# A change to a kernel

A Trainium2 kernel in raw Bass. Each change is traced through the code before it is run; then its result is given, and at the end why.

## The inputs

From the reference program:

~~~python
D_MODEL = 1024
BATCH = 1
SEQ = 1024
DEPTH = 1
ATT_HEADS = 8
HEAD_DIM = 64
D_ATT = ATT_HEADS * HEAD_DIM
Q_BLOCK = 128
ATT_SCALE = HEAD_DIM ** -0.5
FORGET_BIAS_MEAN = 2.0
D_CONV = 256
CONV_WIDTH = 31
POOL_WINDOWS = (2, 4, 8, 16)
N_POOL = len(POOL_WINDOWS)
POOL_GROUP = 64
D_POOL = N_POOL * POOL_GROUP
D_MIX = D_ATT + D_CONV + D_POOL
D_IN = 3 * D_ATT + ATT_HEADS + 2 * D_CONV + D_POOL
D_FF = 2816
FFN_CONV_WIDTH = 3
EPS = 1e-6
NEG = -1e30
DEPTH_2 = 2
CHUNK = 64
N_A_LAYERS = DEPTH_2 // 2
N_B_LAYERS = DEPTH_2 - N_A_LAYERS
RET_HEADS = 8
RET_QK_DIM = D_MODEL // RET_HEADS
RET_V_DIM = 2 * RET_QK_DIM
RET_QK_WIDTH = RET_HEADS * RET_QK_DIM
RET_WIDTH = RET_HEADS * RET_V_DIM
RET_IN_WIDTH = 2 * RET_QK_WIDTH + 2 * RET_WIDTH
DIFF_HEADS = 8
DIFF_HEAD_DIM = D_MODEL // (2 * DIFF_HEADS)
DIFF_V_DIM = 2 * DIFF_HEAD_DIM
DIFF_QK_WIDTH = DIFF_HEADS * 2 * DIFF_HEAD_DIM
DIFF_WIDTH = DIFF_HEADS * DIFF_V_DIM
DIFF_IN_WIDTH = DIFF_QK_WIDTH + DIFF_WIDTH
def setup_inputs(seed=0):
    out = dict(first_inputs(seed))
    for name, value in second_inputs(seed + 1).items():
        if name != "x":
            out[name + "_2"] = value
    return out
def setup_inputs(seed=0):
    import zlib
    import numpy as np
    out = dict(_drawn_inputs(seed))
    spreads = {}
    factors = {'q_norm_g': 7.245,
     'k_norm_g': 6.254,
     'conv_ln_g': 4.063,
     'conv_ln_b': 3.712,
     'post_norm_2': 2.973,
     'kv_norm_2': 3.611,
     'lam_q2_2': 24.224,
     'lam_k2_2': 200.0,
     'sub_norm_b_2': 105.061,
     'lam_k1_2': 3.436}
    for name, (base, spread) in spreads.items():
        noise = np.random.default_rng([zlib.crc32(name.encode()), seed]).standard_normal(out[name].shape)
        drawn = base * np.exp(spread * noise) if base else spread * noise
        out[name] = __import__('jax').numpy.asarray(drawn.astype(out[name].dtype))
    for name, factor in factors.items():
        out[name] = (out[name] * factor).astype(out[name].dtype)
    return out
~~~

## The kernel

This version passes the check below. Parts that the changes do not touch are left out, as marked.

~~~python
from contextlib import ExitStack
import math
import numpy as np
import concourse.bass as bass
from concourse import mybir
from concourse.alu_op_type import AluOpType as ALU
F32 = mybir.dt.float32
F32R = mybir.dt.float32r
BF16 = mybir.dt.bfloat16
ACT = mybir.ActivationFunctionType
AX = mybir.AxisListType.X
P = 128
S = 1024
D = 1024
KT = D // P
NB = S // P
HALF = 512
# ... lines 18 to 22 left out
FF_TILES = 22
RET_HEADS = 8
DIFF_HEADS = 8
LAMBDA_INIT = 0.8 - 0.6 * math.exp(-0.3 * 1)
UNIT = 2048
LN_EXP = "natural_log_exp_and_others"
# ... lines 29 to 44 left out
U_MIX = 0
U_ATT = 4
U_WO = U_ATT + 2 * ATT_PAIRS
U_FFN = U_WO + 4
# ... lines 49 to 54 left out
NU = U_WOB + 4
def build(nc, io, counts, stop=None):
    made = {"pe": {}, "act": {}, "dve": {}}
    with ExitStack() as ctx:
# ... lines 59 to 67 left out
        A = at("A", [P, KT, S], F32, 0)
        HH = at("HH", [P, KT, S], F32R, 32 * K)
        HL = at("HL", [P, KT, S], F32R, 64 * K)
        XR = at("XR", [P, KT, S], F32, 32 * K)
        RAW = at("RAW", [P, UNIT], F32, 96 * K)
        rbx = at("rbx", [P, S], F32, 104 * K)
        xr7 = at("xr7", [P, S], F32, 108 * K)
        WH = [at(f"WH{n}", [P, UNIT], F32R, (112 + 8 * n) * K) for n in range(2)]
        WL = [at(f"WL{n}", [P, UNIT], F32R, (128 + 8 * n) * K) for n in range(2)]
# ... lines 77 to 84 left out
        bs = small_at("bs", [P, NB, 6], F32)
# ... lines 86 to 88 left out
        ones = small_at("ones", [P, P], F32)
# ... lines 90 to 96 left out
        def work(name, shape, dt, off):
            return at(name, shape, dt, W0 + off)
        def ps(name, cols):
            return ctx.enter_context(nc.psum_tensor(name, [P, cols], F32))
        PB = [ps("PB0", 1024), ps("PB1", 1024)]
        TBB, OBB = ps("TBB", 1024), ps("OBB", 1024)
        TB = [TBB[:, 0:HALF], TBB[:, HALF:1024]]
        OB = [OBB[:, 0:HALF], OBB[:, HALF:1024]]
        def sem(name):
            return ctx.enter_context(nc.semaphore(name))
        pe_done, act_done, dve_done = sem("pe_done"), sem("act_done"), sem("dve_done")
        raw_full = [sem("raw_full0"), sem("raw_full1")]
        hi_full = [sem("hi_full0"), sem("hi_full1")]
        gain_in = sem("gain_in")
        gain_out = sem("gain_out")
        unit_split = sem("unit_split")
        unit_begun = sem("unit_begun")
        loaded = sem("loaded")
        x_in = [sem(f"x_in{n}") for n in range(4)]
# ... lines 116 to 121 stand in the diff
        pooled = sem("pooled")
        swapped = sem("swapped")
        swapped_first = [sem(f"swapped_first{n}") for n in range(4)]
        cleared = sem("cleared")
        ffn_sums = sem("ffn_sums")
# ... lines 127 to 129 left out
        def p_(name, n=0, m=None):
            a, k = PAR[name]
            return par[:, a + n:a + n + (k - n if m is None else m)]
        class Engine:
            def __init__(self, e, who):
                self.e, self.who, self.total = e, who, 0
                self.phase = None
                self.fresh = False
            def start(self, phase, after=None):
                self.close()
                self.phase, self.base, self.names, self.iters = phase, self.total, {}, 1
                self.tiles_of = after
                if after:
                    return
                ends = [counts.get(other, {}).get(phase, (1,))[0] for other in ("pe", "act", "dve")]
                if ends[0]:
                    self.e.wait_ge(pe_done, ends[0])
                if ends[1]:
                    self.e.wait_ge(act_done, ends[1])
                if ends[2]:
                    self.e.wait_ge(dve_done, ends[2])
            def close(self):
                if self.phase is not None:
                    per = len(self.names)
# ... lines 154 to 156 left out
            def mark(self, name):
                assert name not in self.names, name
                self.names[name] = len(self.names) + 1
                return 1
        def at_mark(x, other, name, i=None):
            got = counts.get(other, {}).get(x.phase)
            if got is None:
                return 1
            base, per, names = got
            return base + names[name] if i is None else i * per + (base + names[name])
        def done_in(other, phase, name):
            got = counts.get(other, {}).get(phase)
            return got[0] + got[2][name] if got else 1
        def tile_ready(pe, k):
            got = counts.get("dve", {}).get(pe.tiles_of)
            return got[0] + got[2][f"lo{k}"] if got else 1
        def at_last(x, other, name, i):
# ... lines 174 to 176 left out
            base, per, names = got
            assert base + names[name] > per, (x.phase, name)
            return i * per + (base + names[name] - per)
        def mm3(pe, out, wh, wl, xh, xl, start, stop):
            first = pe.e.matmul(out, wh, xh, start=start, stop=False)
            pe.e.matmul(out, wh, xl, start=False, stop=False)
            return pe.e.matmul(out, wl, xh, start=False, stop=stop), first
        def unit(pe, n, i=None, per=0):
            pe.e.wait_ge(unit_split, n + 1 if i is None else i * per + (n + 1))
            pe.fresh = True
# ... lines 187 to 193 stand in the diff
                                ALU.subtract).then_inc(unit_split, 1)
        def dense(pe, out, slot, tile, xh, xl, name, nk=KT, koff=0, kstride=P, toff=1024,
                  woff=0, start=True, stop=True):
            last = None
            for h in range(2):
                for k in range(nk):
                    if pe.tiles_of and h == 0:
                        pe.e.wait_ge(dve_done, tile_ready(pe, k))
                    c = woff + tile * toff + k * kstride
                    last, first = mm3(pe, out[:, h * HALF:(h + 1) * HALF],
                                      WH[slot][:, c:c + P], WL[slot][:, c:c + P],
                                      xh[:, koff + k, h * HALF:(h + 1) * HALF],
                                      xl[:, koff + k, h * HALF:(h + 1) * HALF],
                                      start and k == 0, stop and k == nk - 1)
                    if pe.fresh:
                        first.then_inc(unit_begun, 1)
                        pe.fresh = False
            pe.tiles_of = None
            if name:
                last.then_inc(pe_done, pe.mark(name))
        def dense_unit(pe, outs, slot, xh, xl, names, order=range(KT), each=None, begun=False, step=None):
            order = list(order)
            for k in order:
                if pe.tiles_of:
                    pe.e.wait_ge(dve_done, tile_ready(pe, k))
                for tile in range(2):
                    for h in range(2):
                        c = tile * 1024 + k * P
                        last, first = mm3(pe, outs[tile][:, h * HALF:(h + 1) * HALF],
                                          WH[slot][:, c:c + P], WL[slot][:, c:c + P],
                                          xh[:, k, h * HALF:(h + 1) * HALF],
                                          xl[:, k, h * HALF:(h + 1) * HALF],
                                          k == order[0] and not begun, k == order[-1])
                        if pe.fresh:
                            first.then_inc(unit_begun, 1)
                            pe.fresh = False
                        if k == order[-1] and names[tile][h]:
                            last.then_inc(pe_done, pe.mark(names[tile][h]))
                        elif step and (tile, h) == ((0, 1) if k == order[-1] else (1, 1)):
                            last.then_inc(pe_done, pe.mark(step(k)))
                if each:
                    each(k)
            pe.tiles_of = None
        def warm(pe, bank, n, cols=HALF):
            for _ in range(n):
                pe.e.matmul(bank[:, 0:cols], c_("ident"), con[:, 0:cols], start=True, stop=True,
                            skip_group_check=True)
        def halves(pe, out, w, x, name, start=True, stop=True):
            for h in range(2):
                mm = pe.e.matmul(out[:, h * HALF:(h + 1) * HALF], w, x[:, h * HALF:(h + 1) * HALF],
                                 start=start, stop=stop)
            if name:
                mm.then_inc(pe_done, pe.mark(name))
        sqn = work("sqn", [P, 4, S], F32, 0)
# ... lines 248 to 311 stand in the diff
                                             ALU.subtract).then_inc(dve_done, dve.mark(f"lo{k}"))
# ... lines 313 to 331 stand in the diff
                act.e.wait_ge(dve_done, at_mark(act, "dve", f"acc{k - 3}"))
            act.e.activation(buf[:, 1 + (k - 1) % 3 if k else 0, :], A[:, k, :], ACT.Square).then_inc(
                act_done, act.mark(f"sq{k}"))
        def sum_dve(dve, k, buf=sqn):
            dve.e.wait_ge(act_done, at_mark(dve, "act", f"sq{k}"))
            if k > 1:
                dve.e.wait_ge(dve_done, at_mark(dve, "dve", f"acc{k - 1}"))
            dve.e.tensor_tensor(buf[:, 0, :], buf[:, 0, :], buf[:, 1 + (k - 1) % 3, :], ALU.add).then_inc(
                dve_done, dve.mark(f"acc{k}"))
        def ffn_total_pe(pe):
            pe.e.wait_ge(ffn_sums, KT - 1)
            halves(pe, TBB, ones[:, :], sqn[:, 0, :], "total")
        def total_pe(pe, ph, before, buf, bank):
            pe.start(ph, before)
            pe.e.wait_ge(dve_done, done_in("dve", before, "y4"))
            warm(pe, bank, 3)
            pe.e.wait_ge(dve_done, done_in("dve", before, f"acc{KT - 1}"))
            halves(pe, TBB, ones[:, :], buf[:, 0, :], "total")
        def norm_a_act(act, ph):
            act.start(ph)
            act.e.dma_start(cosr[:, :], io["tabs"][0]).then_inc(tabs, 16)
            act.e.dma_start(sinr[:, :], io["tabs"][1]).then_inc(tabs, 16)
            spill(act)
            act.e.preload_act_table_set(LN_EXP)
            act.e.wait_ge(pe_done, done_in("pe", "ret_first", "total"))
            roots(act, TBB, rbx)
        def total_act(act, ph, out):
            act.start(ph)
            act.e.preload_act_table_set(LN_EXP)
            act.e.wait_ge(pe_done, at_mark(act, "pe", "total"))
# ... lines 362 to 364 left out
        def post_a_act(act, ph):
            total_act(act, ph, rbn)
            for k in range(KT):
                act.e.wait_ge(dve_done, at_mark(act, "dve", f"add{k}"))
                act.e.activation(HH[:, k, :], A[:, k, :], ACT.Copy).then_inc(act_done, act.mark(f"hi{k}"))
                if k >= 4:
                    act.e.wait_ge(pe_done, done_in("pe", "diff_first", f"new{k - 4}"))
# ... lines 372 to 375 left out
        def post_dve(dve, ph, gain, xr_of, split):
            dve.start(ph)
            dve.e.wait_ge(act_done, at_mark(dve, "act", "root"))
            def low(k):
                dve.e.wait_ge(act_done, at_mark(dve, "act", f"hi{k}"))
                dve.e.tensor_tensor(HL[:, k, :], A[:, k, :], HH[:, k, :].bitcast(F32),
                                    ALU.subtract).then_inc(dve_done, dve.mark(f"lo{k}"))
# ... lines 383 to 414 left out
        OUT_BANKS = [PB[0], PB[1], TBB, OBB] * 2
# ... lines 416 to 453 left out
        def out_dve(dve, ph, u0, add, nth=0):
            dve.start(ph)
            low_part(dve, u0 + 1)
            for m in range(KT):
# ... lines 458 to 460 left out
                if add or m < 2:
                    ins = dve.e.tensor_tensor(A[:, m, :], A[:, m, :], OUT_BANKS[m][:, :], ALU.add)
                else:
                    ins = dve.e.tensor_copy(A[:, m, :], OUT_BANKS[m][:, :])
                ins.then_inc(dve_done, dve.mark(f"y{m}"))
# ... lines 466 to 477 left out
            if add:
                for k in (6, 7):
                    gained_low(dve, k, "norm2")
# ... lines 481 to 490 left out
        sbm = work("sbm", [P, 2, S], F32, 8448 + 8 * K)
        us = work("us", [P, 2, S + 16], F32, 8448 + 16 * K)
        sw = work("sw", [P, 2, S + 16], F32, 8448 + 24 * K + 128)
        pw = work("pw", [P, 2, P], F32, 8448 + 33 * K)
        ga = work("ga", [8, 2, S], F32, 8448 + 34 * K)
        gb = work("gb", [8, 2, S], F32, 8448 + 16 * K)
        cumb = work("cumb", [P, S], BF16, 52 * K)
# ... lines 498 to 535 stand in the diff
                act.e.wait_ge(pe_done, at_mark(act, "pe", f"po{c}"))
                act.e.activation(A[:, 6 + c, :], (OBB, TBB)[c][:, :], ACT.Copy,
                                          scale=p_("pscale", c, 1)).then_inc(act_done, act.mark(f"pool_out{c}"))
            act.e.preload_act_table_set(LN_EXP)
            act.e.wait_ge(act_done, at_mark(act, "act", "g_abs"))
# ... lines 541 to 554 stand in the diff
            dve.e.wait_ge(dve_done, at_mark(dve, "dve", "z5"))
            for r in range(3):
# ... lines 557 to 574 stand in the diff
            dve.e.wait_ge(dve_done, at_mark(dve, "dve", "w4_2"))
            e.tensor_copy(s1[:, V:], t1).then_inc(dve_done, dve.mark("w4_3"))
            dve.e.wait_ge(dve_done, at_mark(dve, "dve", "w4_3"))
            e.tensor_tensor(t1, s1[:, V:], s1[:, V - 4:-4], ALU.add).then_inc(dve_done, dve.mark("w8_0"))
            dve.e.wait_ge(dve_done, at_mark(dve, "dve", "w8_0"))
            e.tensor_copy(s1[:, V:], t1).then_inc(dve_done, dve.mark("w8_1"))
            dve.e.wait_ge(dve_done, at_mark(dve, "dve", "w8_1"))
            e.tensor_tensor(t1[64:, :], s1[64:, V:], s1[64:, V - 8:-8], ALU.add).then_inc(dve_done, dve.mark("w16_0"))
# ... lines 583 to 589 stand in the diff
                e.scalar_tensor_tensor(sw[:, c, V + 16:], sw[:, c, V + 16:], c_("winv", c, 1),
                                                us[:, c, V + 16:], ALU.mult, ALU.subtract).then_inc(dve_done, dve.mark(f"pd{c}"))
                dve.e.wait_ge(dve_done, at_mark(dve, "dve", f"pd{c}"))
                e.tensor_tensor(sw[:, c, V:V + 16], t0[:, 16 * c:16 * c + 16],
# ... lines 594 to 602 stand in the diff
            for kept, part in ((pwh, WH), (pwl, WL)):
                ins = e.tensor_copy(kept[:, :], part[(U_MIX + 3) % 2][:, 1024:1024 + HALF])
            ins.then_inc(dve_done, dve.mark("kept"))
            taps(dve, range(4, 8))
            dve.e.wait_ge(pe_done, at_mark(dve, "pe", "fg"))
            e.tensor_scalar(ga[:, 0, :], PB[0][0:8, :], p_("bf")[0:8], None, ALU.add).then_inc(dve_done, dve.mark("gate_z"))
            dve.e.wait_ge(dve_done, at_mark(dve, "dve", "gate_z"))
            low_part(dve, U_ATT)
# ... lines 611 to 615 left out
            e.tensor_tensor(gb[:, 1, :], ga[:, 1, :], gb[:, 1, :], ALU.subtract).then_inc(dve_done, dve.mark("g_log"))
# ... lines 617 to 621 left out
            e.tensor_tensor(gb[:, 1, :], gb[:, 0, :], cumb[0:8, :], ALU.subtract).then_inc(dve_done, dve.mark("g_r1"))
# ... lines 623 to 627 left out
            e.tensor_tensor(gb[:, 0, :], gb[:, 1, :], ga[:, 1, :], ALU.subtract).then_inc(dve_done, dve.mark("g_r2"))
            dve.e.wait_ge(dve_done, at_mark(dve, "dve", "g_r2"))
            e.tensor_copy(cumb[64:72, :], gb[:, 0, :]).then_inc(dve_done, dve.mark("cum_lo"))
        DB, AO = OB[1], OB[0]
# ... lines 632 to 671 left out
        def project(pe, part, i, u0, ahead, freed, bank=DB, begun=False):
# ... lines 673 to 679 left out
            for k in range(k0, k1):
# ... lines 681 to 683 left out
                mm, first = mm3(pe, bank[:, :], WH[n % 2][:, c:c + P], WL[n % 2][:, c:c + P],
# ... lines 685 to 696 left out
        def attend_pe(pe, i, forget, plan, u0, more, fill=None):
            last_evac = [None]
            def scores(t):
# ... lines 700 to 711 left out
                for b in range(0, n if forget else 0, HALF):
                    w = min(HALF, n - b)
                    for c in range(2):
                        pe.e.matmul(PB[c][:, b:b + w], qT[64 * c:64 * c + 64, t * P:(t + 1) * P],
                                    kT[64 * c:64 * c + 64, b:b + w], start=True, stop=False,
                                    skip_group_check=True)
# ... lines 718 to 753 left out
            def values(t):
# ... lines 755 to 765 left out
                else:
                    pe.e.wait_ge(dve_done, at_mark(pe, "dve", f"pt0_{t}_{g}", i))
                    for b in range(t + 1):
                        mm = pe.e.matmul(AO[:, 0:P], PT0[:, b, :], vt[:, b, :], start=b == 0, stop=b == t,
                                         skip_group_check=True)
# ... lines 771 to 786 left out
            def squares(t):
# ... lines 788 to 858 left out
        def rope_half_dve(dve, x, h, i, first=False):
# ... lines 860 to 1407 left out
        def ffn_pe(pe, ph, steps, u0, n=None):
# ... lines 1409 to 1426 left out
                                    pe.tiles_of = "norm2"
# ... lines 1428 to 1455 left out
        def ffn_act(act, ph, steps, u0, j0, n=None):
# ... lines 1457 to 1511 left out
        def ffn_dve(dve, ph, steps, u0, j0, n=None):
# ... lines 1513 to 1612 left out
        RET_OUT = [PB[0], PB[1]] + [OBB, TBB] * 3
# ... lines 1614 to 1617 left out
        def ret_pe(pe, ph):
# ... lines 1619 to 1624 left out
            def gate(f, h, slot, i):
# ... lines 1626 to 1629 left out
                for k in range(KT):
                    c = f * 1024 + k * P
                    mm, first = mm3(pe, OB[h][:, :], WH[slot][:, c:c + P], WL[slot][:, c:c + P],
# ... lines 1633 to 1638 left out
            def out_half(m, h, slot, name):
                cols = slice(h * HALF, (h + 1) * HALF)
                for f in range(2):
                    c = f * 1024 + m * P
                    mm, first = mm3(pe, RET_OUT[m][:, cols], WH[slot][:, c:c + P], WL[slot][:, c:c + P],
# ... lines 1644 to 1785 left out
        def ret_dve(dve, ph):
# ... lines 1787 to 1817 left out
            def body(i, u0):
# ... lines 1819 to 1834 left out
                for c in range(7):
# ... lines 1836 to 1838 left out
                    if c == 0:
                        ins = e.tensor_copy(st[:, 0, :], u)
                    else:
                        dve.e.wait_ge(dve_done, at_mark(dve, "dve", f"st{c}", i))
                        ins = e.scalar_tensor_tensor(st[:, c, :], st[:, c - 1, :], ret(4, i), u, ALU.mult, ALU.add)
# ... lines 1844 to 1876 left out
        def lam_pe(pe):
            pe.e.wait_ge(loaded, 32)
            pe.e.wait_ge(dve_done, at_mark(pe, "dve", "pr1"))
            pe.e.matmul(OB[0][:, 0:2], ones[:, :], tinyp[:, 2:4], start=True, stop=True).then_inc(pe_done, pe.mark("sum"))
        def lam_act(act):
            act.e.wait_ge(pe_done, at_mark(act, "pe", "sum"))
            act.e.activation(tinyp[:, 6:8], OB[0][:, 0:2], ACT.Exp).then_inc(act_done, act.mark("exp"))
        def lam_dve(dve):
            e = dve.e
            e.wait_ge(loaded, 32)
            for n in range(2):
                e.tensor_tensor(tinyp[:, 2 + n:3 + n], p_("lam", 2 * n, 1), p_("lam", 2 * n + 1, 1),
                                         ALU.mult).then_inc(dve_done, dve.mark(f"pr{n}"))
            e.tensor_scalar(tinyp[:, 5:6], p_("sub"), 1.0 - LAMBDA_INIT, None, ALU.mult).then_inc(dve_done, dve.mark("sub"))
            e.tensor_copy(identb[:, :], c_("ident")).then_inc(dve_done, dve.mark("identb"))
            e.tensor_copy(maskb[:, 0, :], c_("cmask")).then_inc(dve_done, dve.mark("mask0"))
            e.tensor_copy(maskb[:, 1, :], c_("bmask")).then_inc(dve_done, dve.mark("mask1"))
        def lam_end_dve(dve):
            e = dve.e
            dve.e.wait_ge(act_done, at_mark(dve, "act", "exp"))
            e.tensor_tensor(tinyp[:, 4:5], tinyp[:, 7:8], tinyp[:, 6:7], ALU.subtract).then_inc(dve_done, dve.mark("l0"))
            dve.e.wait_ge(dve_done, at_mark(dve, "dve", "l0"))
            e.tensor_scalar(tinyp[:, 4:5], tinyp[:, 4:5], LAMBDA_INIT, None, ALU.subtract).then_inc(dve_done, dve.mark("neg_lam"))
# ... lines 1900 to 1907 left out
        def diff_act(act, ph):
            e = act.e
            def body(i, more):
# ... lines 1911 to 1924 left out
                if not more:
                    k = DIFF_HEADS - 1
                    for g in range(2):
                        cols = slice(g * HALF, (g + 1) * HALF)
                        e.wait_ge(dve_done, at_mark(act, "dve", f"at{g}"))
                        e.activation(HH[:, k, cols], A[:, k, cols], ACT.Copy).then_inc(
# ... lines 1931 to 1938 left out
        def diff_dve(dve, ph):
            e = dve.e
            def body(i, more):
                attend_dve(dve, i, False, DIFF_PLAN, U_DIFF, more, () if more else DIFF_EARLY)
                e.wait_ge(act_done, at_mark(dve, "act", "root", i))
# ... lines 1944 to 1947 left out
                for g in range(2):
                    e.wait_ge(pe_done, at_mark(dve, "pe", f"ot{g}", i))
                    e.scalar_tensor_tensor(
                        A[:, tile_of(i, DIFF_HEADS), g * HALF:(g + 1) * HALF].rearrange("p a n -> p (a n)"),
                        TB[g][:, :], tinyp[:, 5:6], sg[:, g * HALF:(g + 1) * HALF],
                        ALU.mult, ALU.mult).then_inc(dve_done, dve.mark(f"at{g}"))
                if not more:
                    k = DIFF_HEADS - 1
                    for g in range(2):
                        cols = slice(g * HALF, (g + 1) * HALF)
                        e.wait_ge(act_done, at_mark(dve, "act", f"hi{k}_{g}"))
                        e.tensor_tensor(HL[:, k, cols], A[:, k, cols], HH[:, k, cols].bitcast(F32),
                                        ALU.subtract).then_inc(dve_done, dve.mark(f"lo{k}_0" if g == 0 else f"lo{k}"))
# ... lines 1961 to 1966 left out
            body(None, False)
        block = ctx.enter_context(nc.Block())
        STOP = stop or 99
# ... lines 1970 to 1978 stand in the diff
                sp.dma_start(RAW[:, :], source.rearrange("u p n -> p (u n)")).then_inc(raw_full[n % 2], 16)
            def plain(n, m):
                load(n, m, io["units"][n:n + 1] if isinstance(m, int) else io["units"][bass.ds(m * 2 + n, 1)])
            def gained(n, m):
                u = n - U_DIFF
                load(n, m, io["gu"][u + 2 * m:u + 2 * m + 1] if isinstance(m, int)
                     else io["gu"][bass.ds(m * 2 + u, 1)])
            def swaps(i):
                for x in "qk":
                    for h in range(2):
                        sp.wait_ge(act_done, at_mark(steps, "act", f"raw{x}{h}", i))
                        raw, turned = rope_buffers(x, h, i, i is None)
                        for a in range(4):
                            b = a ^ 1
                            sp.dma_start(turned[32 * a:32 * a + 32, :], raw[32 * b:32 * b + 32, :]).then_inc(
                                swapped if i is not None else swapped_first[2 * "qk".index(x) + h], 16)
            plain(1, 0)
            with sp.Fori(0, (U_DIFF - 2) // 2) as m:
# ... lines 1997 to 1999 left out
            sp.wait_ge(gain_out, 32 * DIFF_HEADS)
# ... lines 2001 to 2014 left out
        def _(pool):
            def high(n, m, source):
                if n >= 2:
                    pool.wait_ge(unit_begun, m * 2 + n)
                pool.dma_start(WH[n % 2][:, :], source.rearrange("u p n -> p (u n)")).then_inc(hi_full[n % 2], 16)
# ... lines 2020 to 2026 left out
            def product(n):
                d, c, a, b = CONV_PIECES[n]
                weight = p_("dw", CONV_W * c + CONV_W - 1 - d, 1)
                if d == 0:
                    pool.wait_ge(dve_done, done_in("dve", "mix", f"hc{c}"))
                    ins = pool.tensor_scalar(cacc[:, c, a:b], hc[:, c, a:b], weight, p_("dwb", c, 1), ALU.mult, ALU.add)
                else:
                    if n >= 4:
                        pool.wait_ge(conv_taps, ended["sum", n - 2])
                    ins = pool.tensor_tensor(prod[:, n % 2, 0:b - a], hc[:, c, a - d:b - d],
                                             weight.to_broadcast([P, b - a]), ALU.mult)
                ins.then_inc(conv_taps, 1)
                ended["product", n] = len(ended) + 1
            def total(n):
                d, c, a, b = CONV_PIECES[n]
                pool.wait_ge(conv_taps, max(ended["product", n], ended["sum" if n >= 4 else "product", n - 2]))
                if c == 0 and d == DVE_TAPS:
                    pool.wait_ge(dve_done, done_in("dve", "att_first", f"tap{DVE_TAPS - 1}"))
# ... lines 2045 to 2047 left out
            def conv(a, b):
                for n in range(a, b):
                    if n + 1 < len(CONV_PIECES):
                        product(n + 1)
# ... lines 2052 to 2058 stand in the diff
            for n, upto in ((5, 6), (6, 14), (7, 23), (8, 42), (9, 52), (10, 70), (11, 81), (None, len(CONV_PIECES))):
                conv(at_piece, upto)
                at_piece = upto
                if n == U_ATT + 1:
                    pool.wait_ge(dve_done, done_in("dve", "mix", "kept"))
                if n is not None:
                    high(n, 0, io["units"][n:n + 1])
            run(12, U_RET + 1)
            for k in range(1, KT):
                pool.wait_ge(act_done, done_in("act", "ffn_last", f"sq{k}"))
# ... lines 2069 to 2071 left out
            high(U_RET + 1, 0, io["units"][U_RET + 1:U_RET + 2])
            pool.wait_ge(spilled, 16)
            for k in range(KT):
                pool.memset(A[:, k, :], 0.0).then_inc(cleared, 1)
            run(U_RET + 2, U_DIFF)
            pool.wait_ge(gain_out, 32 * DIFF_HEADS)
            with pool.Fori(0, DIFF_HEADS) as m:
                for u in range(2):
                    high(U_DIFF + u, m, io["gu"][bass.ds(m * 2 + u, 1)])
            run(U_WOB, NU)
        @block.tensor
# ... lines 2083 to 2089 stand in the diff
                out_pe(pe, "w_out", U_WO, "att_last", (3, 4, 5))
            if STOP > 4: ffn(pe, ffn_pe)
            if STOP > 5:
                ret_pe(pe, "ret")
                total_pe(pe, "post_a", "ret_last", sqr, PB[0])
                warm(pe, OBB, 3)
                pe.e.wait_ge(act_done, at_mark(pe, "act", "root"))
                warm(pe, OBB, 2)
# ... lines 2098 to 2103 left out
        @block.scalar
        def _(e):
            act = Engine(e, "act")
            e.dma_start(par[:, :], io["par"]).then_inc(loaded, 16)
# ... lines 2108 to 2119 stand in the diff
                ret_act(act, "ret")
                post_a_act(act, "post_a")
            if STOP > 6:
# ... lines 2123 to 2129 left out
        def _(e):
            dve = Engine(e, "dve")
            dve.start("set")
# ... lines 2133 to 2144 stand in the diff
                ret_dve(dve, "ret")
                post_dve(dve, "post_a", "post_a", lambda k: XR[:, k, :], True)
            if STOP > 6:
# ... lines 2148 to 2185 left out
def lay_out(x):
# ... lines 2187 to 2192 left out
    put("norm1", tiles(x["norm1_g"]))
    put("norm2", tiles(x["norm2_g"]))
# ... lines 2195 to 2210 left out
    units = np.zeros((NU, P, UNIT), np.float32)
# ... lines 2212 to 2239 left out
        units[n] = rows(x["w_down"][0], g * 256, 256)
# ... lines 2241 to 2254 left out
def program(new, arrays, stop=None):
    counts = {}
    for _ in range(2):
        nc = new("TRN2", target_bir_lowering=False, num_devices=1)
        io = {n: nc.dram_tensor(n, a.shape, F32, kind="ExternalInput").ap() for n, a in arrays.items()}
        io["out"] = nc.dram_tensor("out", (D, S), F32, kind="ExternalOutput").ap()
        io["xs"] = nc.dram_tensor("xs", (D, S), F32, kind="Internal").ap()
        io["gu"] = nc.dram_tensor("gu", (2 * DIFF_HEADS, P, UNIT), F32, kind="Internal").ap()
        counts = build(nc, io, counts, stop)
    return nc
def kernel(**inputs):
# ... lines 2266 to 2269 left out
    par, units = lay_out(x)
# ... lines 2271 to 2275 left out
~~~

## The check

Each version is built for the chip and then run in the instruction-level simulator with its race detector on. The run must end, and the outputs must be finite and agree with the reference within bounds. A version can fail by a data race, a semaphore race, a deadlock, NaN or inf, wrong values, a read of memory that it has not written, or a refusal by the build. The simulator fills memory that was never written with NaN and refuses most reads of bytes that still belong to an earlier tile.

## Change 1, to the kernel above

~~~diff
--- before.py
+++ after.py
@@ -116,6 +116,7 @@
         tabs = sem("tabs")
         spilled = sem("spilled")
         reloaded = sem("reloaded")
+        w_in = [sem(f"w_in{n}") for n in range(KT // 2)]
         x_again = [sem(f"x_again{n}") for n in range(4)]
         stored = sem("stored")
         conv_taps = sem("conv_taps")
@@ -187,7 +188,7 @@
             return n % 2
         def low_part(dve, n, i=None, per=0):
             s = n % 2
-            full = 16 * (n // 2 + 1) if i is None else i * (8 * per) + 16 * (n // 2 + 1)
+            full = (0 if i is None else i * (8 * per)) + 16 * (n // 2 + s)
             dve.e.wait_ge(raw_full[s], full)
             dve.e.wait_ge(hi_full[s], full)
             dve.e.tensor_tensor(WL[s][:, :], RAW[:, :], WH[s][:, :].bitcast(F32),
@@ -248,64 +249,122 @@
         sq8 = work("sq8", [P, KT, S], F32, 0)
         rbn = work("rbn", [P, S], F32, 16 * K)
         tmn = work("tmn", [P, 2, S], F32, 20 * K)
-        def norm_pe(pe, ph, squares="own"):
+        rb1 = work("rb1", [P, S], F32, 0)
+        def first_chunk(buf, c):
+            return buf[:, :].rearrange("p (t c n) -> p t c n", t=2, c=KT // 2)[:, :, c, :]
+        def norm1_pe(pe, ph):
             pe.start(ph)
-            if squares == "own":
-                for _ in range(16):
-                    pe.e.matmul(TBB[:, 0:P], ones[:, :], ones[:, :], start=True, stop=True, skip_group_check=True)
-                for j in range(KT // 2):
-                    pe.e.wait_ge(dve_done, at_mark(pe, "dve", f"pair{j}"))
-                    halves(pe, PB[0], ones[:, :], sq8[:, 2 * j, :],
-                           f"ss{j}" if j < KT // 2 - 1 else "total", j == 0, j == KT // 2 - 1)
-                lam_pe(pe)
-            warm(pe, TBB, 3)
-            pe.e.wait_ge(act_done, at_mark(pe, "act", "root"))
-            warm(pe, TBB, 2)
+            for _ in range(16):
+                pe.e.matmul(TBB[:, 0:P], ones[:, :], ones[:, :], start=True, stop=True, skip_group_check=True)
+            pe.fresh = True
+            def each(k):
+                if k == 1:
+                    lam_pe(pe)
+                if k == KT - 2:
+                    pe.e.wait_ge(dve_done, at_mark(pe, "dve", f"acc{KT - 1}"))
+                    halves(pe, TBB, ones[:, :], sq8[:, 0, :], "total")
+                if k == KT - 3:
+                    pe.e.wait_ge(unit_split, 1)
+            def first_tiles():
+                for k in range(KT):
+                    pe.e.wait_ge(dve_done, at_mark(pe, "dve", f"rl{k}"))
+                    yield k
+            for k in first_tiles():
+                for tile in range(2):
+                    for h in range(2):
+                        c = tile * 1024 + k * P
+                        last, first = mm3(pe, PB[tile][:, h * HALF:(h + 1) * HALF],
+                                          WH[0][:, c:c + P], WL[0][:, c:c + P],
+                                          HH[:, k, h * HALF:(h + 1) * HALF], HL[:, k, h * HALF:(h + 1) * HALF],
+                                          k == 0, k == KT - 1)
+                        if pe.fresh:
+                            first.then_inc(unit_begun, 1)
+                            pe.fresh = False
+                    if k == KT - 1:
+                        last.then_inc(pe_done, pe.mark(f"p{tile}"))
+                each(k)
+        def norm1_act(act, ph):
+            e = act.e
+            act.start(ph)
+            e.wait_ge(loaded, 32)
+            for c in range(KT // 2):
+                e.wait_ge(w_in[c], 16)
+                ins = e.activation(first_chunk(WH[0], c), first_chunk(RAW, c), ACT.Copy)
+                ins.then_inc(act_done, act.mark(f"wh{c}"))
+                e.wait_ge(x_in[c], 16)
+                for k in (2 * c, 2 * c + 1):
+                    e.activation(HH[:, k, :], A[:, k, :], ACT.Copy, scale=p_("norm1", k, 1)).then_inc(
+                        act_done, act.mark(f"rh{k}"))
+                for k in (2 * c, 2 * c + 1):
+                    e.activation(sq8[:, k, :], A[:, k, :], ACT.Square).then_inc(act_done, act.mark(f"sq{k}"))
+                if c == 1:
+                    lam_act(act)
+            e.wait_ge(pe_done, at_mark(act, "pe", "total"))
+            roots(act, TBB, rb1)
+            for k in range(KT):
+                e.wait_ge(dve_done, at_mark(act, "dve", f"t{k}"))
+                e.wait_ge(pe_done, done_in("pe", "mix", "b1" if k == KT - 1 else f"k{k}"))
+                e.activation(HH[:, k, :], A[:, k, :], ACT.Copy).then_inc(act_done, act.mark(f"hi{k}"))
+        def norm1_dve(dve, ph):
+            e = dve.e
+            dve.start(ph)
+            e.wait_ge(loaded, 32)
+            for c in range(KT // 2):
+                e.wait_ge(act_done, at_mark(dve, "act", f"wh{c}"))
+                e.tensor_tensor(first_chunk(WL[0], c), first_chunk(RAW, c), first_chunk(WH[0], c).bitcast(F32),
+                                ALU.subtract).then_inc(*((unit_split, 1) if c == KT // 2 - 1
+                                                         else (dve_done, dve.mark(f"wl{c}"))))
+                for k in (2 * c, 2 * c + 1):
+                    e.wait_ge(act_done, at_mark(dve, "act", f"rh{k}"))
+                    e.scalar_tensor_tensor(HL[:, k, :], A[:, k, :], p_("norm1", k, 1), HH[:, k, :].bitcast(F32),
+                                           ALU.mult, ALU.subtract).then_inc(dve_done, dve.mark(f"rl{k}"))
+                if c == 0:
+                    lam_dve(dve)
+                for k in (2 * c, 2 * c + 1):
+                    if k == 0:
+                        continue
+                    e.wait_ge(act_done, at_mark(dve, "act", f"sq{k}"))
+                    if k > 1:
+                        e.wait_ge(dve_done, at_mark(dve, "dve", f"acc{k - 1}"))
+                    e.tensor_tensor(sq8[:, 0, :], sq8[:, 0, :], sq8[:, k, :], ALU.add).then_inc(
+                        dve_done, dve.mark(f"acc{k}"))
+            low_part(dve, U_MIX + 1)
+            lam_end_dve(dve)
+            mix_zeros(dve)
+            e.wait_ge(act_done, at_mark(dve, "act", "root"))
+            for c in range(2):
+                e.wait_ge(pe_done, at_mark(dve, "pe", f"p{c}"))
+                e.tensor_tensor(us[:, c, 16:], PB[c][:, :], rb1[:, :], ALU.mult).then_inc(dve_done, dve.mark(f"us{c}"))
+            def low(k):
+                e.wait_ge(act_done, at_mark(dve, "act", f"hi{k}"))
+                e.tensor_tensor(HL[:, k, :], A[:, k, :], HH[:, k, :].bitcast(F32), ALU.subtract).then_inc(
+                    dve_done, dve.mark(f"lo{k}"))
+            for k in range(KT):
+                e.scalar_tensor_tensor(A[:, k, :], A[:, k, :], p_("norm1", k, 1), rb1[:, :],
+                                       ALU.mult, ALU.mult).then_inc(dve_done, dve.mark(f"t{k}"))
+                if k:
+                    low(k - 1)
+                if k == 4:
+                    low_part(dve, U_MIX + 2)
+            low(KT - 1)
         def roots(act, bank, out):
             act.e.activation(out[:, :], bank[:, :], ACT.Ln, scale=1.0 / D,
                              bias=epsc[:, 0:1]).then_inc(act_done, act.mark("ln"))
             act.e.wait_ge(act_done, at_mark(act, "act", "ln"))
             act.e.activation(out[:, :], out[:, :], ACT.Exp, scale=-0.5).then_inc(act_done, act.mark("root"))
-        def root_act(act, squares):
-            if squares == "own":
-                for j in range(KT // 2):
-                    act.e.wait_ge(x_in[j], 16)
-                    act.e.activation(sq8[:, 2 * j, :], A[:, 2 * j, :], ACT.Square).then_inc(
-                        act_done, act.mark(f"sq{j}"))
-                act.e.wait_ge(pe_done, at_mark(act, "pe", "total"))
-                roots(act, PB[0], rbn)
-            else:
-                act.e.preload_act_table_set(LN_EXP)
-                act.e.wait_ge(pe_done, done_in("pe", "ffn_first", "total"))
-                roots(act, TBB, rbn)
-        def pairs_dve(dve, squares, lows=()):
-            if squares == "own":
-                for j in range(KT // 2):
-                    a = 2 * j
-                    dve.e.wait_ge(x_in[j], 16)
-                    dve.e.tensor_tensor(sq8[:, a + 1, :], A[:, 2 * j + 1, :], A[:, 2 * j + 1, :], ALU.mult).then_inc(
-                        dve_done, dve.mark(f"sq{j}"))
-                    dve.e.wait_ge(dve_done, at_mark(dve, "dve", f"sq{j}"))
-                    dve.e.wait_ge(act_done, at_mark(dve, "act", f"sq{j}"))
-                    dve.e.tensor_tensor(sq8[:, a, :], sq8[:, a, :], sq8[:, a + 1, :], ALU.add).then_inc(
-                        dve_done, dve.mark(f"pair{j}"))
-                lam_dve(dve)
-            for n in lows:
-                low_part(dve, n)
-            dve.e.wait_ge(act_done, at_mark(dve, "act", "root"))
-        def norm_act(act, ph, squares="own"):
+        def norm_act(act, ph):
             act.start(ph)
-            root_act(act, squares)
-            if squares == "own":
-                lam_act(act)
+            act.e.preload_act_table_set(LN_EXP)
+            act.e.wait_ge(pe_done, done_in("pe", "ffn_first", "total"))
+            roots(act, TBB, rbn)
             for k in range(KT):
                 act.e.wait_ge(dve_done, at_mark(act, "dve", f"t{k}"))
-                if squares == "summed":
-                    act.e.wait_ge(pe_done, done_in("pe", "ffn_first", "v0_0" if k == KT - 1 else f"k{k}"))
+                act.e.wait_ge(pe_done, done_in("pe", "ffn_first", "v0_0" if k == KT - 1 else f"k{k}"))
                 act.e.activation(HH[:, k, :], tmn[:, k % 2, :], ACT.Copy).then_inc(act_done, act.mark(f"hi{k}"))
-        def norm_dve(dve, ph, gain, squares="own", lows=()):
+        def norm_dve(dve, ph, gain):
             dve.start(ph)
-            pairs_dve(dve, squares, lows)
+            low_part(dve, U_FFN + 1)
+            dve.e.wait_ge(act_done, at_mark(dve, "act", "root"))
             def low(k):
                 dve.e.wait_ge(act_done, at_mark(dve, "act", f"hi{k}"))
                 dve.e.tensor_tensor(HL[:, k, :], tmn[:, k % 2, :], HH[:, k, :].bitcast(F32),
@@ -313,19 +372,16 @@
             for k in range(KT):
                 if k >= 2:
                     dve.e.wait_ge(dve_done, at_mark(dve, "dve", f"lo{k - 2}"))
-                g = 1.0 if gain is None else p_(gain, k, 1)
-                dve.e.scalar_tensor_tensor(tmn[:, k % 2, :], A[:, k, :], g, rbn[:, :],
+                dve.e.scalar_tensor_tensor(tmn[:, k % 2, :], A[:, k, :], p_(gain, k, 1), rbn[:, :],
                                                     ALU.mult, ALU.mult).then_inc(dve_done, dve.mark(f"t{k}"))
                 if k:
                     low(k - 1)
-                if squares == "summed" and k == 4:
+                if k == 4:
                     for b, x in enumerate("gv"):
                         dve.e.wait_ge(pe_done, done_in("pe", "ffn_first", f"{x}0_0"))
                         dve.e.tensor_tensor(PB[b][:, :], PB[b][:, :], rbn[:, :], ALU.mult).then_inc(
                             dve_done, dve.mark(f"scaled_{x}"))
             low(KT - 1)
-            if squares == "own":
-                lam_end_dve(dve)
         def square_act(act, k, done, buf=sqn):
             act.e.wait_ge(dve_done, at_mark(act, "dve", done(k)))
             if k >= 4:
@@ -498,38 +554,33 @@
         sel = work("sel", [P, 8, P], BF16, 54 * K)
         def mix_pe(pe, ph):
             pe.start(ph, "norm1")
-            slot = unit(pe, U_MIX)
-            dense_unit(pe, PB, slot, HH, HL, ((None, "p0"), (None, "p1")))
+            pe.tiles_of = None
             slot = unit(pe, U_MIX + 1)
-            pe.e.wait_ge(act_done, at_mark(pe, "act", "us0"))
-            dense(pe, PB[0], slot, 0, HH, HL, "b0")
-            pe.e.wait_ge(act_done, at_mark(pe, "act", "us1"))
-            dense(pe, PB[1], slot, 1, HH, HL, "b1")
+            pe.e.wait_ge(act_done, done_in("act", "norm1", "exp"))
+            pe.e.wait_ge(act_done, done_in("act", "norm1", "ln"))
+            dense_unit(pe, (TBB, OBB), slot, HH, HL, ((None, "b0"), (None, "b1")), range(KT), None, False,
+                       lambda k: f"k{k}")
             slot = unit(pe, U_MIX + 2)
-            pe.e.wait_ge(act_done, at_mark(pe, "act", "sb0"))
-            dense(pe, PB[0], slot, 0, HH, HL, "a0")
-            pe.e.wait_ge(act_done, at_mark(pe, "act", "sb1"))
-            dense(pe, PB[1], slot, 1, HH, HL, "a1")
+            pe.e.wait_ge(dve_done, done_in("dve", "norm1", "us1"))
+            pe.tiles_of = "norm1"
+            dense_unit(pe, PB, slot, HH, HL, ((None, "a0"), (None, "a1")))
             slot = unit(pe, U_MIX + 3)
             pe.e.wait_ge(dve_done, at_mark(pe, "dve", "hc0"))
             dense(pe, PB[0], slot, 0, HH, HL, "fg")
             pe.e.wait_ge(pooled, 64)
             for c in range(2):
                 pe.e.wait_ge(dve_done, at_mark(pe, "dve", f"pool{c}"))
-                pe.e.wait_ge(dve_done, at_mark(pe, "dve", "hc1"))
+                pe.e.wait_ge(act_done, at_mark(pe, "act", "sb1"))
                 halves(pe, (OBB, TBB)[c], pw[:, c, :], sw[:, c, 16:], f"po{c}")
         def mix_act(act, ph):
             act.start(ph)
-            act.e.wait_ge(dve_done, at_mark(act, "dve", "z3"))
+            act.e.wait_ge(dve_done, done_in("dve", "norm1", "z3"))
             for g in range(4):
                 r = 64 * (g % 2)
                 act.e.dma_start(pw[r:r + 64, g // 2, r:r + 64], io["pw"][g]).then_inc(pooled, 16)
             for c in range(2):
-                act.e.wait_ge(pe_done, at_mark(act, "pe", f"p{c}"))
-                act.e.activation(us[:, c, 16:], PB[c][:, :], ACT.Copy).then_inc(act_done, act.mark(f"us{c}"))
-            for c in range(2):
-                act.e.wait_ge(pe_done, at_mark(act, "pe", f"b{c}"))
-                act.e.activation(sbm[:, c, :], PB[c][:, :], ACT.Sigmoid).then_inc(act_done, act.mark(f"sb{c}"))
+                act.e.wait_ge(dve_done, at_mark(act, "dve", f"bs{c}"))
+                act.e.activation(sbm[:, c, :], (TBB, OBB)[c][:, :], ACT.Sigmoid).then_inc(act_done, act.mark(f"sb{c}"))
             act.e.wait_ge(dve_done, at_mark(act, "dve", "gate_z"))
             act.e.activation(ga[:, 1, :], ga[:, 0, :], ACT.Abs).then_inc(act_done, act.mark("g_abs"))
             for c in range(2):
@@ -541,14 +592,12 @@
             act.e.activation(gb[:, 0, :], ga[:, 1, :], ACT.Exp, scale=-1.0).then_inc(act_done, act.mark("g_exp"))
             act.e.wait_ge(act_done, at_mark(act, "act", "g_exp"))
             act.e.activation(ga[:, 1, :], gb[:, 0, :], ACT.Ln, bias=1.0).then_inc(act_done, act.mark("g_ln"))
-        def mix_dve(dve, ph):
+        def mix_zeros(dve):
             e = dve.e
-            dve.start(ph)
             e.memset(us[:, :, 0:16], 0.0).then_inc(dve_done, dve.mark("z1"))
             e.memset(sw[:, :, 0:16], 0.0).then_inc(dve_done, dve.mark("z2"))
             e.memset(pw[:, :, :], 0.0).then_inc(dve_done, dve.mark("z3"))
             e.memset(cumb[:, :], 0.0).then_inc(dve_done, dve.mark("z4"))
-            low_part(dve, U_MIX + 1)
             dve.e.wait_ge(dve_done, at_mark(dve, "dve", "z4"))
             e.memset(sel[:, :, :], 0.0)
             e.memset(tinyp[:, 1:2], 0.0).then_inc(dve_done, dve.mark("z5"))
@@ -557,18 +606,24 @@
                 ins = e.tensor_copy(sel[32 * r:32 * r + 8, :, :],
                                     c_("ident")[0:8, 0:8].unsqueeze(2).to_broadcast([8, 8, P]))
             ins.then_inc(dve_done, dve.mark("sel"))
+        def mix_dve(dve, ph):
+            e = dve.e
+            dve.start(ph)
+            for c in range(2):
+                e.wait_ge(pe_done, at_mark(dve, "pe", f"b{c}"))
+                e.tensor_tensor((TBB, OBB)[c][:, :], (TBB, OBB)[c][:, :], rb1[:, :], ALU.mult).then_inc(
+                    dve_done, dve.mark(f"bs{c}"))
+            low_part(dve, U_MIX + 3)
             V = 16
             def add(dst, a, b, name, lo=0):
                 e.tensor_tensor(dst[lo:], a[lo:], b[lo:], ALU.add).then_inc(dve_done, dve.mark(name))
                 dve.e.wait_ge(dve_done, at_mark(dve, "dve", name))
-            dve.e.wait_ge(act_done, at_mark(dve, "act", "us0"))
             u0, s0 = us[:, 0, :], sw[:, 0, :]
             add(s0[:, V:], u0[:, V:], u0[:, V - 1:-1], "w2_0")
             t0, t1 = tsum[:, 0, :], tsum[:, 1, :]
             e.tensor_tensor(t0[64:, :], s0[64:, V:], s0[64:, V - 2:-2], ALU.add).then_inc(dve_done, dve.mark("w4_0"))
             dve.e.wait_ge(dve_done, at_mark(dve, "dve", "w4_0"))
             e.tensor_copy(s0[64:, V:], t0[64:, :]).then_inc(dve_done, dve.mark("w4_1"))
-            dve.e.wait_ge(act_done, at_mark(dve, "act", "us1"))
             u1, s1 = us[:, 1, :], sw[:, 1, :]
             add(s1[:, V:], u1[:, V:], u1[:, V - 1:-1], "w2_1")
             e.tensor_tensor(t1, s1[:, V:], s1[:, V - 2:-2], ALU.add).then_inc(dve_done, dve.mark("w4_2"))
@@ -583,7 +638,6 @@
             dve.e.wait_ge(dve_done, at_mark(dve, "dve", "w16_0"))
             e.tensor_copy(s1[64:, V:], t1[64:, :]).then_inc(dve_done, dve.mark("w16_1"))
             dve.e.wait_ge(dve_done, at_mark(dve, "dve", "w16_1"))
-            low_part(dve, U_MIX + 2)
             for c in range(2):
                 inv = c_("inv16", 16 * c, 16)
                 e.tensor_tensor(t0[:, 16 * c:16 * c + 16], sw[:, c, V:V + 16], inv, ALU.mult).then_inc(dve_done, dve.mark(f"m16_{c}"))
@@ -594,9 +648,9 @@
                                          us[:, c, V:V + 16], ALU.subtract).then_inc(dve_done, dve.mark(f"pool{c}"))
             for c in range(2):
                 dve.e.wait_ge(pe_done, at_mark(dve, "pe", f"a{c}"))
+                dve.e.wait_ge(act_done, at_mark(dve, "act", f"sb{c}"))
                 e.tensor_tensor(hc[:, c, :], PB[c][:, :], sbm[:, c, :], ALU.mult).then_inc(dve_done, dve.mark(f"hc{c}"))
-                if c == 0:
-                    low_part(dve, U_MIX + 3)
+                if c:
                     dve.e.wait_ge(dve_done, at_mark(dve, "dve", "hc0"))
                     taps(dve, range(0, 4))
             dve.e.wait_ge(unit_split, U_MIX + 4)
@@ -1970,9 +2024,9 @@
         @block.sync
         def _(sp):
             for n in range(4):
+                sp.dma_start(first_chunk(RAW, n), first_chunk(io["units"][0], n)).then_inc(w_in[n], 16)
                 sp.dma_start(A[:, 2 * n:2 * n + 2, :],
                              io["xT"].rearrange("(k p) s -> p k s", p=P)[:, 2 * n:2 * n + 2, :]).then_inc(x_in[n], 16)
-            sp.dma_start(RAW[:, :], io["units"][0]).then_inc(raw_full[0], 16)
             steps = Engine(sp, "sp")
             def load(n, m, source):
                 sp.wait_ge(unit_split, m * 2 + n)
@@ -2052,7 +2106,7 @@
                     if n >= 2:
                         total(n)
             pool.wait_ge(x_in[3], 16)
-            for n in range(U_ATT + 1):
+            for n in range(1, U_ATT + 1):
                 high(n, 0, io["units"][n:n + 1])
             product(0)
             at_piece = 0
@@ -2083,7 +2137,7 @@
         def _(e):
             pe = Engine(e, "pe")
             idle(pe, "set")
-            norm_pe(pe, "norm1")
+            norm1_pe(pe, "norm1")
             if STOP > 1: mix_pe(pe, "mix")
             if STOP > 2: att_pe(pe, "att")
             if STOP > 3:
@@ -2108,12 +2162,12 @@
             e.dma_start(con[:, :], io["con"]).then_inc(loaded, 16)
             idle(act, "set")
             e.preload_act_table_set(LN_EXP)
-            norm_act(act, "norm1")
+            norm1_act(act, "norm1")
             if STOP > 1: mix_act(act, "mix")
             if STOP > 2: att_act(act, "att")
             if STOP > 3:
                 out_act(act, "w_out", True)
-                norm_act(act, "norm2", "summed")
+                norm_act(act, "norm2")
             if STOP > 4: ffn(act, ffn_act, "tile")
             if STOP > 5:
                 norm_a_act(act, "norm_a")
@@ -2133,12 +2187,12 @@
             e.memset(ones[:, :], 1.0).then_inc(dve_done, dve.mark("ones"))
             e.memset(epsc[:, :], EPS).then_inc(dve_done, dve.mark("eps"))
             e.memset(mean1[:, :], 1.0 / P).then_inc(dve_done, dve.mark("mean1"))
-            norm_dve(dve, "norm1", "norm1", lows=(U_MIX,))
+            norm1_dve(dve, "norm1")
             if STOP > 1: mix_dve(dve, "mix")
             if STOP > 2: att_dve(dve, "att")
             if STOP > 3:
                 out_dve(dve, "w_out", U_WO, True, 2)
-                norm_dve(dve, "norm2", "norm2", "summed", (U_FFN + 1,))
+                norm_dve(dve, "norm2", "norm2")
             if STOP > 4: ffn(dve, ffn_dve, "tile")
             if STOP > 5:
                 ret_tabs_dve(dve, "norm_a")
~~~

### Trace

1. The hunks in the diff's order.
   - New semaphores `w_in[0..3]`.
   - `low_part`: threshold becomes `16 * (n // 2 + s)`, touching `raw_full` and `hi_full`.
   - `norm_pe` is replaced by `norm1_pe/act/dve`, with a chunked unit 0, `rb1` at work offset 0, `HH`/`HL` holding gain*x, `A` scaled in place, and `PB`, `TBB`, `OBB`.
   - The norm2 helpers lose the `squares` option.
   - `mix_pe/act/dve`: unit 1 goes to `TBB`/`OBB` on unnormalised tiles, `bs{c}` scales it, unit 2 goes to `PB`, and the zeroing moves to `mix_zeros` in norm1.
   - Sync loads unit 0 in four chunks; Pool starts at unit 1.
   - Call sites are renamed.

2. Thresholds. Unit 0 now increments neither `raw_full[0]` nor `hi_full[0]`, because `plain(1, 0)` and `range(1, U_ATT + 1)` start at 1. For n=1, s=1 the wait is 16, the first increment of slot 1. For n=2, s=0 it is 16, the first of slot 0. For n=3 it is 32, and for n=4 it is 32 (units 2 and 4). With `i`, even units drop by 16 and odd ones are unchanged, matching one missing DMA on slot 0. The counts agree.

3. Chunks. `first_chunk` views 2048 columns as t=2, c=4, n=256, so chunk c holds columns `1024t + 256c ..`, which are k = 2c and 2c+1 for both tiles. PE reads `c = tile * 1024 + k * P`; k=6 gives 768 and 1792, both in chunk 3. ACT waits `w_in[c]`, then copies `RAW` into `WH[0]` as F32R. DVE waits `wh{c}` and writes `WL[0]`. PE waits `rl{k}`, which follows `wl{c}` in DVE order. Chunk 3 increments `unit_split` instead; is it covered? `if k == KT - 3: pe.e.wait_ge(unit_split, 1)` runs after k=5, before chunk 3's first read. Also `rl6` follows it on DVE.

4. `RAW` reuse. `load(1)` waits `unit_split` 1, raised by the chunk-3 subtraction, which waited `wh3`. Both readers, ACT and DVE, have therefore finished. `WH[0]` is refilled by `high(2)` after `unit_begun` 2. Unit 0's first matmul gives 1 (through `pe.fresh = True`) and unit 1's first gives 2. Matmuls complete in program order, so unit 0's reads are over.

5. Sum of squares. ACT writes `sq8[:, k, :]`; `acc{k}` waits `sq{k}` and `acc{k-1}`; k=1 reads tile 0, covered because `sq0` precedes `sq1`. PE waits `acc7` at k=6 and puts `total` in `TBB`. Is `rb1`, which aliases `sq8[:, 0, :]`, written too early? `roots` follows the wait on `total`, which read that tile after `acc7`. That closes it.

6. Lambda chain: could it cycle? PE's `lam_pe` after k=1 needs `pr1`, issued by DVE at c=0 after `rl1`. ACT waits `sum` at c=1 after `sq3`. PE's k=0 and 1 need only c=0 work, so there is no cycle. `lam_pe` writes `OBB[:, 0:2]`, and unit 1 waits `exp` before writing `OBB` and `ln` before writing `TBB`.

7. Zeroing. `us` begins at 8448+16K = 24832, inside `sq8` tiles 6 and 7. `mix_zeros` follows `acc7` on DVE, which waited `sq7`, so ACT's writes are over; DVE's own reads are covered by its wait on `l0` in `lam_end_dve`, issued after `acc7`. `sw` starts at 33152, above `sq8`'s 32768. The `z4` and `z5` lookups run in norm1, where those names are now marked. `mix_act` uses `done_in("dve", "norm1", "z3")`. Some gate lines of `mix_dve` are left out and cannot be inspected.

8. Scaling after the product. `us{c}` waits `root` and `p{c}`, then multiplies `PB[c]` by `rb1`. The normaliser depends only on the column, so it commutes with the weights. `bs{c}` scales `TBB`/`OBB` before `Sigmoid`, and `sb{c}` waits it. VectorE writes fp32 to PSUM with one PSUM input, which the Trainium skill's page "PSUM — Partial Sum Buffer" permits.

9. Replacement of `HH`/`HL` while unit 1 reads them. `step` marks `k0..k6` after (tile 1, h 1). At k=7, `names[0][1]` is `b0`, so the first branch takes it and no `k7` exists. ACT asks for `b1` at k=7, which is marked. Trip k=0: t0 on DVE, ACT waits t0 and `k0`, writes `HH[0]`; DVE waits `hi0` and writes `HL[0]`. Trip 4: `low_part(dve, U_MIX + 2)` follows low(3). Trip 7 ends with `low(6)`, and `low(7)` follows the loop. Each rewrite follows PE's last old read. Unit 2 sets `tiles_of = "norm1"` and so waits `lo{k}`.

10. `A` in place. `t{k}` overwrites x after `root`, which follows all ACT reads `rh`/`sq` in ACT order. Is x needed afterwards? The mix already overwrites `A[:, 6 + c, :]` with `pool_out`, and a `reloaded` semaphore exists; the reloading lines are left out. `pool_out` waits `po{c}`, which follows `pool{c}` and hence `low(7)`, so it cannot overrun the last read.

11. Cross-phase deadlock. norm1 on ACT waits for mix marks of PE. `pe.start(ph, "norm1")` returns before the phase-end waits, so PE enters mix. Unit 1 needs `unit_split` 2, from `low_part(U_MIX + 1)`, issued on DVE before any t. Trip 4's `low_part` needs `hi_full[0]`=16, from `high(2)`, needing `unit_begun` 2, which unit 1's first matmul gives. In mix, `low_part(U_MIX + 3)` needs `unit_begun` 3, from unit 2's first matmul, needing `unit_split` 3, `us1` and `lo0`, all in norm1. Unit 3 waits `hc0`, which needs `a0` and `sb0`. No cycle appears.

12. Banks late in mix. Unit 2 writes `PB` after `us1`, which follows `us0`. `fg` writes `PB[0]` after `hc0`; DVE may then read `PB[1]`, another bank. `po` writes `OBB`/`TBB` after `sb1`, which follows `sb0` on ACT's FIFO; each waited its `bs`. The dropped `hc1` wait guarded nothing visible in those banks. `hc{c}` gained the `sb{c}` wait that the old PE ordering gave.

13. Same-engine reads: `us1` is read by the pooling sums with no named wait. `dve.start("mix")` waits DVE's own base count, covering all of norm1. If hidden `tsum` or `hc` shares work offset 0 with `rb1`, their writes come after `bs1`, the last reader, and after DVE's own wait on `w2_0`, which covers it. Moving `taps(dve, range(0, 4))` behind `hc1` keeps the marks, and Pool's conv waits on `hc{c}` and `tap` marks of DVE.

14. Norm2: `low_part(dve, U_FFN + 1)` before `root` matches the former `lows` tuple, and the `k`, `v0_0` and `scaled` steps are unchanged.

15. No fault was found. The riskiest access is ACT and DVE rewriting `HH`/`HL` while unit 1 consumes the old values; it is closed by the wait on `k{k}` or `b1` before `hi{k}`. What remains uncertain lies in left-out lines using renamed marks or `A`. The forecast is a pass.

Verdict before the run: it passes the check (chance of passing: 86 in 100).

### Result

The version passed the check. It also gave the right result on a Trainium2 chip.

## Why change 1 passed

A near version failed with a data race:

~~~text
RaceCondition: Single-core race (core 0)
READ(sbm_89) without proper synchronization with prior op WRITE(sbm_89) which is Activation instruction #38, but this READ is only synchronized with Activation instructions through #33.
Prior Instruction I-6383 : ACT Activation wait:S[dve_done]>=54 out=[dt.float32@sbm_89_set:[[2048, 128], [1, 1024]]] in=[dt.float32@TBB_set:[[1024, 128], [1, 1024]], 0, 1, 0] func=ActivationFunctionType.Sigmoid  update:S[act_done]++1
[cut]
~~~

From that version to this one:

~~~diff
--- before.py
+++ after.py
@@ -649,4 +649,5 @@
             for c in range(2):
                 dve.e.wait_ge(pe_done, at_mark(dve, "pe", f"a{c}"))
+                dve.e.wait_ge(act_done, at_mark(dve, "act", f"sb{c}"))
                 e.tensor_tensor(hc[:, c, :], PB[c][:, :], sbm[:, c, :], ALU.mult).then_inc(dve_done, dve.mark(f"hc{c}"))
                 if c:
~~~

The change could most easily have broken at `hc{c}`, where DVE multiplies `PB[c]` by `sbm[:, c, :]`, which ACT writes with `Sigmoid`. In the kernel before the change PE carried that order: it waited `sb{c}` before issuing the unit 2 product marked `a{c}`, so DVE's wait on `a{c}` implied that the sigmoid had finished.

The new `mix_pe` issues the unit 2 products after waits on `unit_split`, `us1` and the `lo{k}` marks, none of which follows a sigmoid. The mark `a{c}` therefore covers ACT only as far as `hi7` of norm1 and says nothing about the `Sigmoid` writes. What restores the order is the added line `dve.e.wait_ge(act_done, at_mark(dve, "act", f"sb{c}"))` before the product.

The near version lacks exactly that line. Its message names a write of `sbm` by the ACT `Sigmoid` reading `TBB`, which is `sb0`, and a read synchronised with ACT only through instruction #33 while the write is #38. The reading instruction's id is cut, but the only printed reader of `sbm` is the `hc{c}` product.

The deciding rule is that a consumer on another engine needs a wait that covers the producer's completion. The skill's architecture page says that engines run in parallel and synchronise only through semaphores, and the message enforces it. The passing version ran correctly on a chip; the near version on a chip is not run.

The trace in hindsight. The forecast was right. Step 12 holds the deciding point: it says `hc{c}` "gained the `sb{c}` wait that the old PE ordering gave". Step 15 instead ranked the `HH`/`HL` rewrite as riskiest; that too is closed by `k{k}` or `b1`.

Step 10 rested on left-out reload lines, step 13 on the left-out placement of `tsum` and `hc`, and step 7 on gate lines left out. The pass settles these for the simulator, and the correct chip result agrees.

To carry over. When a change removes a matmul engine's wait on another engine's mark, check whether a third engine relied on it indirectly, and that its own wait now covers the producer before it reads.
